# A change to a kernel

A Trainium2 kernel in Tile. Each change is traced through the code before it is run; then its result is given, and at the end why.

## The inputs

From the reference program:

~~~python
D_MODEL = 1024
BATCH = 1
SEQ = 1024
DEPTH = 1
N_MIXERS = 4
N_HEADS = 16
HEAD_DIM = D_MODEL // N_HEADS
BLOCK_Q = 128
CHUNK = 128
GMLP_GROUPS = 8
GMLP_DIM = D_MODEL
LORA_W = 64
LORA_A = 64
LORA_G = 128
N_EXPERTS = 16
N_GROUPS = 4
EXPERTS_PER_GROUP = N_EXPERTS // N_GROUPS
TOP_K = 2
D_EXPERT = 512
ALPHA = (2 * DEPTH) ** 0.25
BETA = (8 * DEPTH) ** -0.25
LN_EPS = 1e-5
GN_EPS = 64e-5
kernel_name = "hybrid_fox_gmlp_stickbreak_rwkv7_grouped_moe"
~~~

The reference program's inputs, by name, type and shape:

~~~text
x: float32 [1, 1024, 1024]
ln1_g: float32 [1, 1024]
ln1_b: float32 [1, 1024]
ln2_g: float32 [1, 1024]
ln2_b: float32 [1, 1024]
fox_w_in: float32 [1, 1024, 4112]
fox_b_f: float32 [1, 16]
fox_w_out: float32 [1, 1024, 1024]
gm_w_in: float32 [0, 1024, 2048]
gm_b_in: float32 [0, 2048]
gm_ln_g: float32 [0, 1024]
gm_ln_b: float32 [0, 1024]
gm_w_s: float32 [0, 8, 128, 128]
gm_b_s: float32 [0, 8, 128]
gm_w_out: float32 [0, 1024, 1024]
sb_w_in: float32 [0, 1024, 3072]
sb_w_out: float32 [0, 1024, 1024]
rw_mu: float32 [0, 6, 1024]
rw_w_rkv: float32 [0, 3, 1024, 1024]
rw_w0: float32 [0, 1024]
rw_w1: float32 [0, 1024, 64]
rw_w2: float32 [0, 64, 1024]
rw_a0: float32 [0, 1024]
rw_a1: float32 [0, 1024, 64]
rw_a2: float32 [0, 64, 1024]
rw_g1: float32 [0, 1024, 128]
rw_g2: float32 [0, 128, 1024]
rw_k_k: float32 [0, 1024]
rw_k_a: float32 [0, 1024]
rw_r_k: float32 [0, 16, 64]
rw_gn_g: float32 [0, 1024]
rw_gn_b: float32 [0, 1024]
rw_w_out: float32 [0, 1024, 1024]
router_w: float32 [1024, 16]
router_b: float32 [16]
moe_w_gate: float32 [1, 16, 1024, 512]
moe_w_up: float32 [1, 16, 1024, 512]
moe_w_down: float32 [1, 16, 512, 1024]
~~~

## The kernel

This version passes the check below. Parts that the changes do not touch are left out, as marked.

~~~python
import math
from contextlib import ExitStack
import numpy as np
import concourse.bass as bass
import concourse.bacc as bacc
import concourse.tile as tile
from concourse import mybir
from concourse.bass_utils import run_bass_kernel_spmd
F32 = mybir.dt.float32
F16 = mybir.dt.float16
BF16 = mybir.dt.bfloat16
I32 = mybir.dt.int32
AF = mybir.ActivationFunctionType
OP = mybir.AluOpType
AX = mybir.AxisListType.X
PSUM = bass.MemoryType.PSUM
DRAM = bass.MemoryType.DRAM
S, D, H, HD = 1024, 1024, 16, 64
NT, KT, NP = S // 128, D // 128, H // 2
E, DE, NG, EG = 16, 512, 4, 4
# ... lines 21 to 23 left out
WS = 64.0
RWS = 1.0 / WS
PS = 16384.0
VW = 2 * HD + 2
CW = (16.0, 2.0 ** -4, 2.0 ** -12)
BIG = 1e30
CAP = 160
CH = 128
NA, CA, TA = 1, 80, 5
GS = 1024.0
QG = 2
EARLY = ((12, 5), (13, 6))
FETCH = (0,0,1,2,3,5,7,7)
LASTF = 7
NORM = {3:(((0,"vv"),),),4:(((1,"av"),),((2,"av"),),),6:(((4,"av"),),),7:(((3,"vm"),),((5,"av"),),),9:(((7,"ap"),),),11:(((6,"av"),),)}
LASTN = "av,vv".split(",")
ORDER_AT = (5, 7)
PEX = False
NCJ = -(-(S - CAP) // CH)
REG = CAP + NCJ * CH
SLOTS = 2 * S + NA * CA
MAXCH = max(min((SLOTS - k * (CAP + 1)) // CH, k * (NCJ - 1)) + k for k in range(1, E + 1) if k * (CAP + 1) <= SLOTS)
NAMES = ["x", "ln1_g", "ln1_b", "ln2_g", "ln2_b", "fox_w_in", "fox_b_f", "fox_w_out",
         "router_w", "router_b", "moe_w_gate", "moe_w_up", "moe_w_down"]
def dram_ap(t, offset, ap):
    return bass.AP(tensor=t.tensor, offset=t.offset + offset, ap=ap)
class Kern:
    def __init__(self, tc, I, out):
        self.tc, self.nc, self.I, self.out = tc, tc.nc, I, out
        self.fill_q = []
    def split(self, h, l, src, scale, he):
        nc = self.nc
        if he == "act":
            nc.scalar.activation(h, src, AF.Copy, scale=scale)
        else:
            nc.gpsimd.tensor_scalar(h, src, scale, 1.0, op0=OP.mult, op1=OP.mult)
        nc.vector.scalar_tensor_tensor(l, src, scale, h, op0=OP.mult, op1=OP.subtract)
    def tr(self, out, in_):
        n = in_.shape[0]
        self.nc.tensor.transpose(out, in_, self.identf[:n, :n])
# ... lines 64 to 70 stand in the diff
    def flush(self):
        self.fill(1e9)
    def mm3(self, p, ah, al, bh, bl, first, last):
        nc = self.nc
        nc.tensor.matmul(p, ah, bh, start=first, stop=False)
        nc.tensor.matmul(p, ah, bl, start=False, stop=False)
        return nc.tensor.matmul(p, al, bh, start=False, stop=last)
    def consts(self, pool, tmp):
        nc = self.nc
        jp = tmp.tile([128, 128], I32, name="jp")
        nc.gpsimd.iota(jp, pattern=[[1, 128]], base=0, channel_multiplier=-1)
        self.identf = pool.tile([128, 128], F32, name="identf")
        nc.vector.tensor_scalar(self.identf, jp, 0.0, None, op0=OP.is_equal)
        self.identh = pool.tile([128, 128], F16, name="identh")
        nc.vector.tensor_copy(self.identh, self.identf)
        self.before = pool.tile([128, 128], BF16, name="before")
        nc.vector.tensor_scalar(self.before, jp, 0.0, None, op0=OP.is_gt)
        self.ones = pool.tile([128, 128], BF16, name="ones")
        nc.vector.memset(self.ones, 1.0)
    def front(self, pv, ps):
        nc, I = self.nc, self.I
        x = I["x"].rearrange("b s d -> (b s) d")
        w_k, xTh, xTl = self.w_k, self.xTh, self.xTl
        xr = {}
        def load_x(t):
            xr[t] = pv.tile([128, D], F32, name="xr", bufs=3)
            nc.sync.dma_start(xr[t], x[t * 128:(t + 1) * 128, :])
        wv0, wv1 = ((pv.tile([128, KT, 512], F16, name=f"wvh{i}"), pv.tile([128, KT, 512], F16, name=f"wvl{i}"))
                    for i in range(2))
        def load_wv(half, wv, he):
            for k, m in ((0,1),(1,1),(2,1),(3,1),(4,2),(6,2)) if half == 0 else ((0, 2), (2, 2), (4, 2), (6, 2)):
                r = pv.tile([128, 2, 512], F32, name="wvr", bufs=4)[:, :m, :]
                ks = slice(k, k + m)
                nc.sync.dma_start(r, w_k[:, ks, 2048 + half * 512:2048 + (half + 1) * 512])
                self.split(wv[0][:, ks, :], wv[1][:, ks, :], r, WS, he)
        def transp_x(t):
            ts = slice(t * 128, (t + 1) * 128)
            if t >= 2:
# ... lines 109 to 111 left out
                for i, x in enumerate((xTh, xTl)):
# ... lines 113 to 129 left out
        nc.sync.dma_start(wfr, w_k[:, :, 3072:3072 + H])
# ... lines 131 to 134 left out
        self.split(wfh, wfl, wfr, WS, "pool")
        pf = ps.tile([128, NT, H], F32, name="pf")
        for t in range(NT):
# ... lines 138 to 143 left out
            if t == 2:
                self.load_w(0)
# ... lines 146 to 149 left out
            ts = slice(t * 128, (t + 1) * 128)
# ... lines 151 to 169 left out
        for n, cdiv in enumerate((15, 13, 11, 9, 7, 5, 3)):
# ... lines 171 to 176 left out
        for t in range(NT):
            self.tr(pc[:, t // 4, (t % 4) * 128:(t % 4 + 1) * 128], lf[:, t, :])
        lfT = pv.tile([H, S], F32, name="lfT")
        nc.vector.tensor_copy(lfT, pc.rearrange("p a b -> p (a b)"))
        zeros = pv.tile([H, 1], F32, name="zeros")
        nc.gpsimd.memset(zeros, 0.0)
        cT = pv.tile([H, S], F32, name="cT")
        nc.vector.tensor_tensor_scan(cT, lfT, zeros.to_broadcast([H, S]), 0.0, op0=OP.add, op1=OP.add)
        cp = pv.tile([H, 3, S], F16, name="cp")
        r1, r2 = (pv.tile([H, S], F32, name=f"cr{n}", tag="xr", bufs=3) for n in range(2))
        nc.vector.tensor_scalar(cp[:, 0], cT, 1.0 / CW[0], None, op0=OP.mult)
        nc.vector.scalar_tensor_tensor(r1, cp[:, 0], -CW[0], cT, op0=OP.mult, op1=OP.add)
        nc.vector.tensor_scalar(cp[:, 1], r1, 1.0 / CW[1], None, op0=OP.mult)
        nc.vector.scalar_tensor_tensor(r2, cp[:, 1], -CW[1], r1, op0=OP.mult, op1=OP.add)
        nc.vector.tensor_scalar(cp[:, 2], r2, 1.0 / CW[2], None, op0=OP.mult)
        nc.sync.dma_start(self.c_d, cp)
        zt = pv.tile([128, D], F32, name="zt")
        nc.gpsimd.memset(zt, 0.0)
        nc.sync.dma_start(self.acc[S:, :], zt)
    def v_units(self, t, half, wv):
        nc = self.nc
        st = {}
        ts = slice(t * 128, (t + 1) * 128)
        def unit(k):
            if k == 0:
                st["p"] = self.psj.tile([128, 512], F32, name="pj", bufs=2)
            p = st["p"]
            self.mm3(p, self.xTh[:, k, ts], self.xTl[:, k, ts], wv[0][:, k, :], wv[1][:, k, :],
                     k == 0, k == KT - 1)
            if k == KT - 1:
                v = self.V[half][t].rearrange("p (a c) -> p a c", c=VW)
                p3 = p.rearrange("p (a c) -> p a c", c=64)
                vh, vl = v[:, :, :HD], v[:, :, HD + 2:]
                nc.gpsimd.memset(v[:, :, HD:HD + 2], 1.0)
                nc.scalar.activation(vh, p3, AF.Copy, scale=RWS)
# ... lines 212 to 228 stand in the diff
            c = self.c_d[2 * hp + j]
            self.nc.sync.dma_start(self.QB[hp % 2][o + 3:o + 6, j, :], c)
            self.nc.sync.dma_start(self.KX[hp % 2][o:o + 3, 2 * j + 1, :], c)
    def bias_rows(self):
        nc, wk = self.nc, self.wk
        w = wk.tile([3, 2, S], F16, name="cw", tag="s", bufs=3)
        for n, sign in enumerate((1.0, -1.0)):
            nc.gpsimd.memset(w[:, n, :], sign * CW[0])
            for m in (1, 2):
                nc.gpsimd.affine_select(w[:, n, :], w[:, n, :], pattern=[[0, S]], compare_op=OP.is_gt,
                                        fill=sign * CW[m], base=m, channel_multiplier=-1)
        self.QB = [wk.tile([128, 2, S], F16, name=f"qb{n}") for n in range(2)]
        self.KX = [wk.tile([128, 4, S], F16, name=f"kx{n}") for n in range(2)]
        for q, k in zip(self.QB, self.KX):
            for j in range(2):
                o = (1 - j) * 64
                nc.gpsimd.memset(q[o:o + 64, j, :], 0.0)
                nc.vector.memset(k[o:o + 64, 2 * j + 1, :], 0.0)
                nc.sync.dma_start(q[o:o + 3, j, :], w[:, 0, :])
                nc.sync.dma_start(k[o + 3:o + 6, 2 * j + 1, :], w[:, 1, :])
        self.identb = wk.tile([128, 128], BF16, name="identb")
        nc.vector.tensor_copy(self.identb, self.identf)
        self.mask = wk.tile([128, 128], BF16, name="mask")
        nc.vector.tensor_scalar(self.mask, self.before, BIG, None, op0=OP.mult)
    def proj_units(self, hp):
        nc, wk = self.nc, self.wk
        st = {}
        def unit(n, c, k):
            h, l = self.W[hp, n]
            cs = slice(c * 512, (c + 1) * 512)
            if k == 0:
                st["p"] = self.psj.tile([128, 512], F32, name="pj", bufs=2)
            p = st["p"]
            if n < 2:
                self.mm3(p, h[:, k, :], l[:, k, :], self.xTh[:, k, cs], self.xTl[:, k, cs],
                         k == 0, k == KT - 1)
            else:
                t = k // 2
                ts = slice(c * 512 + t * 128, c * 512 + (t + 1) * 128)
# ... lines 268 to 270 left out
            if k < KT - 1:
                return
            with self.tc.high_priority():
                evac(n, c, p, cs)
        def evac(n, c, p, cs):
            if n == 2:
                sg = self.SG[hp, c] = wk.tile([128, 512], F32, name="sg", bufs=3)
                nc.scalar.activation(sg, p, AF.Tanh, scale=0.5 * RWS)
                nc.gpsimd.tensor_scalar(sg, sg, 0.5, 0.5, op0=OP.mult, op1=OP.add)
                return
            if n == 0 and c == 0:
                self.QA[hp] = wk.tile([128, 2, S], F16, name="qa", bufs=2)
            sc = -RWS * HD ** -0.5 if n == 0 else RWS
            for j in range(2):
                a, o = (slice(h * 64, (h + 1) * 64) for h in (j, 1 - j))
                if n == 0:
                    hi = self.QA[hp][a, j, cs]
                    nc.scalar.activation(hi, p[a], AF.Copy, scale=sc)
                    nc.vector.scalar_tensor_tensor(self.QB[hp % 2][a, j, cs], p[a], sc, hi, op0=OP.mult, op1=OP.subtract)
                    nc.scalar.activation(self.QA[hp][o, j, cs], p[a], AF.Copy, scale=sc)
                else:
                    hi = self.KX[hp % 2][a, 2 * j:2 * j + 2, cs]
                    nc.scalar.activation(hi, p[a, None, :].to_broadcast([64, 2, 512]), AF.Copy, scale=sc)
                    nc.vector.scalar_tensor_tensor(self.KX[hp % 2][o, 2 * j, cs], p[a], sc, hi[:, 0, :], op0=OP.mult,
                                                   op1=OP.subtract)
        return [(0.66, lambda n=n, c=c, k=k: unit(n, c, k)) for n in range(3) for c in range(2)
                for k in range(KT)]
    def attn_s(self, hp, i, j, ps):
        nc, wk = self.nc, self.wk
        n = (i + 1) * 128
        qb = slice(i * 128, (i + 1) * 128)
        sp = ps.tile([128, S], F32, name="sp", bufs=2)
        for c in range((n + 511) // 512):
            ks = slice(512 * c, min(n, 512 * (c + 1)))
            nc.tensor.matmul(sp[:, ks], self.QA[hp][:, j, qb], self.KX[hp % 2][:, 2 * j, ks], start=True, stop=False)
            nc.tensor.matmul(sp[:, ks], self.QB[hp % 2][:, j, qb], self.KX[hp % 2][:, 2 * j + 1, ks], start=False,
# ... lines 307 to 313 stand in the diff
        nc.scalar.activation(hl[:, :n], s[:, :n], AF.Copy, scale=PS)
        nc.vector.scalar_tensor_tensor(hl[:, n:], s[:, :n], PS, hl[:, :n], op0=OP.mult, op1=OP.subtract)
        pT = wk.tile([128, 2 * NT, 128], F16, name="pT", bufs=5)[:, :2 * (i + 1), :]
        nc.sync.dma_start_transpose(pT, hl)
        return pT
    def attn_o(self, hp, i, j, pT, ps):
        nc, wk = self.nc, self.wk
        hd = 2 * hp + j
        nb = QG if hp < NP - 1 else 1
        if i % nb == 0 and j == 0:
            self.o_ps = ps.tile([128, QG, 2, HD + 1], F32, name="ops", bufs=2)
        V = self.V[hd // 8]
        vo = hd % 8 * VW
        vh, vl = slice(vo, vo + HD + 1), slice(vo + HD + 2, vo + VW)
        o = self.o_ps[:, i % nb, j, :]
        for b in range(i + 1):
            nc.tensor.matmul(o, pT[:, b, :], V[b][:, vh], start=(b == 0), stop=False)
            nc.tensor.matmul(o[:, :HD], pT[:, b, :], V[b][:, vl], start=False, stop=False)
            nc.tensor.matmul(o, pT[:, i + 1 + b, :], V[b][:, vh], start=False, stop=(b == i))
        if j == 0 or i % nb < nb - 1:
            return
        T = self.o_ps[:, :nb]
        r = wk.tile([128, QG, 2, 1], F32, name="ro", bufs=2)[:, :nb]
        nc.vector.reciprocal(r, T[:, :, :, HD:])
# ... lines 338 to 344 stand in the diff
        ts = slice((i + 1 - nb) * 128, (i + 1) * 128)
        def turn():
# ... lines 347 to 357 stand in the diff
        self.fill_q += self.proj_units(0)
        self.load_w(1)
        gates = 2 * KT
        step = (3 * gates * 0.66 + 0.195 * sum(range(1, NT + 1)) * 2) / per
        due = step
        ready = {}
        def start(n):
            if n < len(todo):
                hp = todo[n][0]
                if n % per == 0:
                    while len(self.fill_q) > gates:
                        self.fill(0.1)
# ... lines 370 to 376 stand in the diff
            start(n)
        for n, (hp, i, j) in enumerate(todo):
            if n == per * (NP - 1):
# ... lines 380 to 398 stand in the diff
        w1 = self.big.tile([128, 2, KT, 512], F16, name="wo1", tag="xTh")
        self.wo[1] = (w1[:, 0], w1[:, 1])
        for k in range(0, KT, 2):
            r = self.wk.tile([128, 2, 512], F32, name="wor", tag="qa", bufs=2)
            nc.sync.dma_start(r, self.wo_k[:, k:k + 2, 512:])
            self.split(w1[:, 0, k:k + 2, :], w1[:, 1, k:k + 2, :], r, WS, "act" if k % 4 else "pool")
        ring = self.big.tile([128, 4, D], F32, name="ring", tag="xTl")
        self.RES = {t: ring[:, t, :] for t in range(4)}
        self.XA = {}
        self.gb = [p2.tile([128, D], F32, name=f"gb{i}") for i in range(2)]
        for t, n in zip(self.gb, ("ln1_g", "ln1_b")):
            nc.sync.dma_start(t, dram_ap(I[n], 0, [[0, 128], [1, D]]))
        self.rw = p2.tile([128, KT, E], F32, name="rw", tag="xh", bufs=2)
        nc.sync.dma_start(self.rw, I["router_w"].rearrange("(k p) e -> p k e", p=128))
        self.rwh, self.rwl = (p2.tile([128, KT, E], F16, name=n) for n in ("rwh", "rwl"))
        self.split(self.rwh, self.rwl, self.rw, WS, "pool")
        self.rb = p2.tile([128, E], F32, name="rb")
        nc.sync.dma_start(self.rb, dram_ap(I["router_b"], 0, [[0, 128], [1, E]]))
        def io(name, n, pattern, base, cm=0, dt=F32):
            t = p2.tile([128, n], dt, name=name)
            nc.gpsimd.iota(t, pattern=pattern, base=base, channel_multiplier=cm,
                           allow_small_or_imprecise_dtypes=True)
            return t
        self.wdesc = io("wdesc", E, [[-1, E]], E)
        self.wasc = io("wasc", E, [[1, E]], 1)
        self.tokid = io("tokid", NT, [[128, NT]], 0, 1, F16)
        self.place = io("place", CAP, [[1, CAP]], 0, 0, F16)
        self.spare = io("spare", 1, [[0, 1]], S, 1)
        self.tg = p2.tile([128, NT, 2, 4], F16, name="tg")
        nc.gpsimd.memset(self.tg[:, :, :, 1], 1.0)
        nc.gpsimd.tensor_copy(self.tg[:, :, :, 0], self.tokid[:, :, None].to_broadcast([128, NT, 2]))
        self.oh = p2.tile([128, NT, 2, E], BF16, name="ohs")
        self.rank = p2.tile([128, NT, 2], F32, name="rank")
        self.asum = None
        self.LA, self.LG, self.idx, self.dst, self.gate, self.HH = {}, {}, {}, {}, {}, {}
    def load_wo0(self, k):
        nc = self.nc
# ... lines 436 to 444 stand in the diff
        cs = slice(c * 512, (c + 1) * 512)
        def unit(k):
            if k == 0:
                self.OP[t, c] = self.psj.tile([128, 512], F32, name="pj", bufs=2)
            p = self.OP[t, c]
            wh, wl = self.wo[c]
            self.mm3(p, self.oTh[:, k, ts], self.oTl[:, k, ts], wh[:, k, :], wl[:, k, :], k == 0, k == KT - 1)
            if k == KT - 1:
                xa = self.p2.tile([128, 512], F32, name="xh", bufs=2)
                nc.sync.dma_start(xa, self.I["x"][0, ts, cs])
                nc.vector.scalar_tensor_tensor(self.RES[t][:, cs], xa, ALPHA * WS, p, op0=OP.mult, op1=OP.add)
                if c == 1:
                    self.norm1(t)
                    tiles = range(TA) if t < TA else range(TA, NT)
                    self.logits(t, tiles)
                    if t == tiles[-1]:
                        self.route(tiles)
                    with self.tc.issue_after(self.exp.ins) if t == NT - 1 else ExitStack():
                        nc.scalar.activation(self.RES[t], self.RES[t], AF.Copy, scale=ALPHA)
                    (nc.scalar if t >= 6 else nc.sync).dma_start(self.acc[ts, :], self.RES[t])
        return [(0.66, lambda k=k: unit(k)) for k in range(KT)]
    def ln(self, res, eps, cut):
        nc, pool, (g, b) = self.nc, self.p2, self.gb
        st = pool.tile([128, 2, 6], F32, name="bst", bufs=2)
        for c in range(2):
            nc.vector.bn_stats(st[:, c, :], res[:, c * 512:(c + 1) * 512])
        mv = pool.tile([128, 2], F32, name="mv", bufs=2)
        nc.vector.bn_aggr(mv, st)
        mean = mv[:, 0:1]
        v, vh, y, a = (pool.tile([128, 1], F32, name=n, bufs=2) for n in ("lv", "lvh", "ly", "la"))
        nc.vector.tensor_scalar(v, mv[:, 1:2], eps, None, op0=OP.add)
        nc.vector.tensor_scalar(y.bitcast(I32), v.bitcast(I32), -0.5, float(0x5f3759df), op0=OP.mult, op1=OP.add)
        nc.vector.tensor_scalar(vh, v, -0.5, None, op0=OP.mult)
        nc.vector.scalar_tensor_tensor(res, res, mean, g, op0=OP.subtract, op1=OP.mult)
        for _ in range(3):
            nc.vector.scalar_tensor_tensor(a, y, vh, y, op0=OP.mult, op1=OP.mult)
# ... lines 481 to 483 left out
    def norm1(self, t):
        nc = self.nc
        res = self.RES[t]
        cut = [slice(0, D // 2), slice(D // 2, D)] if t >= 7 else [slice(0, D)]
        self.ln(res, EPS * WS * WS, cut)
        ts = slice(t * 128, (t + 1) * 128)
# ... lines 490 to 494 left out
    def logits(self, t, tiles):
        nc, ps = self.nc, self.psr
        if t == tiles[0]:
            self.PR = ps.tile([128, 2 * len(tiles) + 12, E], F32, name="pr", bufs=1)
# ... lines 499 to 510 left out
        for k in range(KT):
            self.exp_in = self.mm3(self.PR[:, t - tiles[0], :], hT[:, k, :], hT[:, KT + k, :], self.rwh[:, k, :], self.rwl[:, k, :],
                     k == 0, k == KT - 1)
    def route(self, tiles):
        nc, p2, ps = self.nc, self.p2b, self.psr
        nt, t0 = len(tiles), tiles[0]
# ... lines 517 to 538 left out
        V.reduce_max(gm, gs, axis=AX)
# ... lines 540 to 553 left out
        V.reduce_max(x1, f4(q1), axis=AX)
# ... lines 555 to 557 left out
        V.reduce_max(x2, f4(q2), axis=AX)
        V.tensor_tensor(oh[:, :, 1, :], f4(q2), x2.to_broadcast([128, nt, E]), op=OP.is_equal)
        prev = self.asum
        for n in range(nt):
            terms = [(prev, self.ones)] if prev is not None else []
            terms += [(oh[:, q, j, :], self.ones) for q in range(n) for j in range(2)] + [(oh[:, n, j, :], self.before) for j in range(2)]
            for k, (m, w) in enumerate(terms):
# ... lines 565 to 567 left out
        if 1:
            V.reduce_sum(ns, oh.rearrange("p t j e -> p e t j"), axis=mybir.AxisListType.XY)
            if prev is None:
# ... lines 571 to 576 left out
        V.reduce_sum(rank, pd, axis=AX)
# ... lines 578 to 582 left out
        for q in (0, 1, 2) if prev is None else (2,0,1):
# ... lines 584 to 589 left out
            if prev is None:
                self.LA[q] = p2.tile([128, E], F32, name=f"la{q}")
                V.tensor_copy(self.LA[q][:m, :ne], ll)
            else:
                self.idx[o] = p2.tile([128, E], I32, name=f"idx{q}")
                self.indexed = V.tensor_tensor(self.idx[o][:m, :ne], ll, self.LA[q][:m, :ne], op=OP.add)
        if prev is None:
            self.idxa = p2.tile([128, NA], I32, name="idxa")
            V.tensor_copy(self.idxa[:CA, :], self.LA[0][:CA, :NA])
        gsum, gr, pg = sm("gsum", (1,)), sm("gr", (1,)), sm("pd", (2, E))
        V.tensor_tensor(pg, oh, sc[:, :, None, :].to_broadcast([128, nt, 2, E]), op=OP.mult)
        V.reduce_sum(gg, pg, axis=AX)
        V.reduce_sum(gsum, gg, axis=AX)
# ... lines 603 to 612 left out
        for q in (0, 1, 2) if prev is None else (2,0,1):
# ... lines 614 to 619 left out
            if prev is None:
                self.LG[q] = p2.tile([128, 3, E], F32, name=f"lg{q}")
                V.tensor_copy(self.LG[q][:m, :, :ne], ll)
                if q == 0:
                    self.targets("a", CA, NA, self.LA[q], self.LG[q])
# ... lines 625 to 627 left out
    def targets(self, key, m, ne, idx, lg):
        nc, p2 = self.nc, self.p2b
        dst = self.dst[key] = p2.tile([128, ne], I32, name=f"dst{key}")
        gate = self.gate[key] = p2.tile([128, ne], F32, name=f"gate{key}")
# ... lines 632 to 647 left out
    def load_chunk(self, n):
# ... lines 649 to 660 left out
        for c in range(shape[1] // nk):
# ... lines 662 to 667 left out
            ks = slice(c * nk, (c + 1) * nk)
            nc.sync.dma_start(r, src[:, ks, :])
            self.sp_n += 1
            if e == NA:
                with self.tc.issue_after(self.exp.ins), self.tc.issue_after(self.indexed.ins):
                    self.split(h[:, ks, :], l[:, ks, :], r, WS, "act")
            else:
                with self.tc.issue_after(self.turned.ins) if e == 2 and 4 * kind + c >= 4 else ExitStack():
                    self.split(h[:, ks, :], l[:, ks, :], r, WS, ("act", "pool")[self.sp_n % 2 if e != 1 else 0])
# ... lines 677 to 683 left out
    def gather_first(self, xg):
# ... lines 685 to 688 left out
        nc.gpsimd.indirect_dma_start(
            out=xg[:n, :], out_offset=None, in_=self.hl_d[:TA * 128, :],
            in_offset=bass.IndirectOffsetOnAxis(ap=self.idxa[:n, e:e + 1], axis=0))
# ... lines 692 to 696 left out
    def gather(self, job):
# ... lines 698 to 700 left out
        for q, (o, n) in enumerate(self.parts(job)):
            xg = self.p3b.tile([128, 2 * D], F16, name=f"xg{q}", bufs=2)
            idx = self.idx[o]
            self.got = nc.gpsimd.indirect_dma_start(
                out=xg[:n, :], out_offset=None, in_=self.hl_d,
                in_offset=bass.IndirectOffsetOnAxis(ap=idx[:n, e:e + 1], axis=0))
            if n > 64 and e >= NA:
                nc.sync.dma_start_transpose(xT[:, :8, o - jo:o - jo + n], xg[:n, :8 * 128])
            for c in range(8 if n > 64 and e >= NA else 0, 2 * KT, 8):
# ... lines 710 to 712 left out
                self.turned = (nc.vector.tensor_copy if e >= NA else nc.scalar.copy)(xT[:, c:c + 8, o - jo:o - jo + n], p)
        self.XT[job] = xT
    def up_mm(self, gu, job, f):
# ... lines 716 to 719 left out
        fs = slice(f * 128, (f + 1) * 128)
        for q, (wh, wl) in enumerate(((gh, gl), (uh, ul))):
# ... lines 722 to 724 left out
    def up(self, job, f, ps):
# ... lines 726 to 730 left out
        fs = slice(f * 128, (f + 1) * 128)
        gu = ps.tile([128, 2, n], F32, name="gu", bufs=3)
        with self.tc.issue_after(self.exp_in.ins) if e < NA and jo == 0 and f >= 2 else ExitStack():
# ... lines 734 to 741 left out
    def down(self, job, ps):
# ... lines 743 to 750 left out
        if big:
            (o, n), = big
            mb = slice(o - jo, o - jo + n)
            p = ps.tile([128, 2, 512], F32, name="yp", bufs=1)
        first = job in self.JOBS[:NA]
        for cc in ((0,), (1,)) if end or first else ((0, 1),):
          with self.tc.issue_after(self.listed.ins) if first and 1 in cc else ExitStack():
            for f in range(FT) if big else ():
                for c in cc:
                    cs = slice(c * 512, (c + 1) * 512)
                    nc.tensor.matmul(p[:n, c, :], hh[:, f, mb], dh[:, f, cs], start=(f == 0), stop=False)
                    nc.tensor.matmul(p[:n, c, :], hh[:, f, mb], dl[:, f, cs], start=False, stop=False)
                for c in cc:
                    cs = slice(c * 512, (c + 1) * 512)
                    nc.tensor.matmul(p[:n, c, :], hl[:, f, mb], dh[:, f, cs], start=False, stop=(f == FT - 1))
          if 1:
            if big and 1 in cc:
                if last:
                    self.last_rows(job, o, n, [p[:n, c, :] for c in range(2)])
                else:
# ... lines 771 to 773 left out
                    with self.tc.issue_after(self.got.ins) if e < NA else ExitStack():
# ... lines 775 to 780 left out
    def down_small(self, job, o, n):
# ... lines 782 to 786 left out
        ms = slice(o - jo, o - jo + n)
        yT = self.YT[job] = p3b.tile([128, KT, n], F32, name="yT", bufs=1)
        if n > 32:
            p = self.psr.tile([128, KT, n], F32, name="yp2", tag="pr", bufs=1)
            for k in range(KT):
                ds = slice(k * 128, (k + 1) * 128)
# ... lines 793 to 795 left out
        else:
            p = self.psr.tile([128, KT, 2, n], F32, name="yp2", tag="pr", bufs=1)
            for k in range(KT):
                ds = slice(k * 128, (k + 1) * 128)
# ... lines 800 to 806 left out
    def key(self, job, o):
        return "a" if job in self.JOBS[:NA] else o
    def part_gate(self, job, o, n):
        return self.gate[self.key(job, o)][:n, job[0]:job[0] + 1]
    def add_rows(self, job, o, n, yr):
        self.nc.gpsimd.indirect_dma_start(
            out=self.acc, out_offset=bass.IndirectOffsetOnAxis(ap=self.dst[self.key(job, o)][:n, job[0]:job[0] + 1], axis=0),
            in_=yr[:n, :], in_offset=None, compute_op=OP.add)
    def rows(self, job):
        nc, p3b, ps = self.nc, self.p3b, self.psr
        for o, n in self.parts(job):
# ... lines 818 to 822 left out
            for c in range(2):
                p = ps.tile([64, 512], F32, name="yq", tag="tp", bufs=2)
                pq.append(p[:n, :])
# ... lines 826 to 834 left out
    def slots(self):
# ... lines 836 to 852 left out
        add = sm("add", [E])
        nc.gpsimd.iota(add, pattern=[[REG, E]], base=0, channel_multiplier=0, allow_small_or_imprecise_dtypes=True)
# ... lines 855 to 857 left out
        nc.vector.reduce_sum(su, pr, axis=AX)
# ... lines 859 to 886 left out
    def order(self):
# ... lines 888 to 892 left out
        V.reduce_max(x, q, axis=AX)
# ... lines 894 to 906 left out
        V.reduce_sum(pos, q, axis=AX)
# ... lines 908 to 920 left out
        self.R += [p2.tile([128, S], F16, name="ordR", tag="xh", bufs=2) for _ in range(2)]
        for n in range(NT):
            V.tensor_scalar(self.R[n], place, pos[:, n:n + 1], None, op0=OP.is_equal)
        here, late = po.tile([128, NT], F32, name="ordh"), po.tile([128, NT], F32, name="ordl")
        nc.gpsimd.iota(here, pattern=[[128, NT]], base=0, channel_multiplier=1, allow_small_or_imprecise_dtypes=True)
        V.tensor_scalar(late, here, inc[:, E - 2:E - 1], float(S), op0=OP.is_ge, op1=OP.mult)
        self.late = late
    def perm(self):
# ... lines 929 to 936 left out
        V.tensor_tensor(self.sidx, self.late, ll, op=OP.add)
    def room(self, i):
        if not self.ROOM:
            for t in (self.p2.tile([128, D], F32, name="fr", tag="hlr"), self.p2b.tile([128, D], F32, name="fr", tag="res"),
                      self.p2b.tile([128, D], F32, name="fr", tag="hT")):
                self.ROOM.append(t)
        if len(self.ROOM) <= i < 5:
            self.ROOM.append(self.p3b.tile([128, D], F32, name="fr", tag="xg0", bufs=2))
# ... lines 945 to 949 left out
    def behind(self):
        st = ExitStack()
        for ins in self.mark:
            st.enter_context(self.tc.issue_after(ins.ins))
        return st
    def fetch(self, idx, n, i):
        r = self.room(i)
        self.nc.gpsimd.indirect_dma_start(out=r[:n, :], out_offset=None, in_=self.acc[:S, :],
                                          in_offset=bass.IndirectOffsetOnAxis(ap=idx, axis=0))
        return r[:n, :]
    def put(self, idx, r):
        put = self.nc.gpsimd.indirect_dma_start(out=self.out, out_offset=bass.IndirectOffsetOnAxis(ap=idx, axis=0),
                                          in_=r, in_offset=None, bounds_check=S - 1, oob_is_err=False)
        self.tc.declare_no_dep(put.ins, group="out", reason="rows of their own")
        self.tc.add_to_no_dep_group("out", put.ins)
    def step(self, k):
# ... lines 966 to 968 left out
        if k == LASTF:
            job = self.JOBS[-1]
            self.AG = {o: self.fetch(self.idx[o][:n, job[0]:job[0] + 1], n, NT + q) for q, (o, n) in enumerate(self.parts(job))}
# ... lines 972 to 976 left out
    def last_rows(self, job, o, n, ps):
# ... lines 978 to 980 left out
        for c in range(2):
            cs = slice(c * 512, (c + 1) * 512)
# ... lines 983 to 986 left out
    def again_all(self):
# ... lines 988 to 991 left out
        with tc.For_i(0, k, 1):
            for o, r in self.LR.items():
                m = r.shape[0]
                nc.gpsimd.indirect_dma_start(out=self.acc, out_offset=bass.IndirectOffsetOnAxis(ap=self.dst[o][:m, e:e + 1], axis=0),
                                             in_=r, in_offset=None)
            self.overflow(n)
            with tc.tile_pool(name="py", bufs=1, side="right") as py:
                for t in range(NT):
                    ts = slice(t * 128, (t + 1) * 128)
# ... lines 1001 to 1004 left out
    def overflow(self, n):
        tc, nc, I, lst = self.tc, self.nc, self.I, self.lst
        with tc.tile_pool(name="po", bufs=1, side="right") as po, \
                tc.tile_pool(name="pso", bufs=1, space=PSUM) as ps:
            with tc.For_i(0, n, 1) as i:
# ... lines 1010 to 1014 left out
                off = po.tile([128, NT * 2], F32, name="ooff")
                nc.vector.tensor_scalar(off, self.pos, vs, None, op0=OP.subtract)
                R = po.tile([128, NT * 2, CH], F16, name="oR")
                pi = ps.tile([128, 4], F32, name="oidxp")
                for q in range(NT * 2):
                    nc.vector.tensor_scalar(R[:, q, :], self.place[:, :CH], off[:, q:q + 1], None, op0=OP.is_equal)
# ... lines 1021 to 1028 left out
                for kind, nm in enumerate(("moe_w_gate", "moe_w_up", "moe_w_down")):
# ... lines 1030 to 1032 left out
                    w.append(wt)
                xp = po.tile([128, 2 * D], F16, name="oxp")
                nc.gpsimd.indirect_dma_start(out=xp, out_offset=None, in_=self.hl_d,
                                             in_offset=bass.IndirectOffsetOnAxis(ap=idx[:, 0:1], axis=0))
# ... lines 1037 to 1067 left out
                nc.gpsimd.indirect_dma_start(out=self.acc, out_offset=bass.IndirectOffsetOnAxis(ap=dst[:, 0:1], axis=0),
                                             in_=y, in_offset=None, compute_op=OP.add)
    def norm2(self, po, group):
# ... lines 1071 to 1074 left out
        for q, (x, r, (st_on, on)) in enumerate(group):
            if st_on == "a":
                junk = r if r is not x else self.p2.tile([128, D], F16, name="fjunk", tag="xh", bufs=2)[:m, :]
                st = po.tile([128, 8], F32, name="fst", bufs=2)[:m]
                nc.scalar.activation(junk, x, AF.Copy, accum_out=st[:, 0:1])
                V.tensor_scalar(st[:, 1:2], st[:, 0:1], -1.0 / D, None, op0=OP.mult)
                V.tensor_scalar(mv[:, q, 0:1], st[:, 0:1], 1.0 / D, None, op0=OP.mult)
                for c in range(2):
                    cs = slice(c * (D // 2), (c + 1) * (D // 2))
                    nc.scalar.activation(junk[:, cs], x[:, cs], AF.Square, bias=st[:, 1:2], accum_out=st[:, 3 + c:4 + c])
                V.reduce_sum(st[:, 2:3], st[:, 3:5], axis=AX)
                V.tensor_scalar(mv[:, q, 1:2], st[:, 2:3], 1.0 / D, None, op0=OP.mult)
            else:
                bst = po.tile([128, 2, 6], F32, name="fbst", bufs=2)[:m]
                for c in range(2):
                    V.bn_stats(bst[:, c, :], x[:, c * 512:(c + 1) * 512])
                V.bn_aggr(mv[:, q, :], bst)
            if on != "p":
                V.scalar_tensor_tensor(r, x, mv[:, q, 0:1], gm, op0=OP.subtract, op1=OP.mult)
        V.tensor_scalar(v, mv[:, :, 1:2], EPS, None, op0=OP.add)
        V.tensor_scalar(y.bitcast(I32), v.bitcast(I32), -0.5, float(0x5f3759df), op0=OP.mult, op1=OP.add)
        V.tensor_scalar(v, v, -0.5, None, op0=OP.mult)
        for _ in range(3):
            V.tensor_tensor(a, y, v, op=OP.mult)
            V.tensor_tensor(a, a, y, op=OP.mult)
            V.scalar_tensor_tensor(y, a, 1.5, y, op0=OP.add, op1=OP.mult)
        for q, (x, r, (st_on, on)) in enumerate(group):
            if on == "v":
                V.scalar_tensor_tensor(r, r, y[:, q], bm, op0=OP.mult, op1=OP.add)
            elif on == "m":
                nc.scalar.activation(r, r, AF.Copy, scale=y[:, q])
                nc.gpsimd.tensor_tensor(r, r, bm, op=OP.add)
            else:
                V.scalar_tensor_tensor(a[:, q], mv[:, q, 0:1], -1.0, y[:, q], op0=OP.mult, op1=OP.mult)
                nc.scalar.activation(r, x, AF.Identity, scale=y[:, q], bias=a[:, q])
                nc.gpsimd.tensor_tensor(r, r, gm, op=OP.mult)
                nc.gpsimd.tensor_tensor(r, r, bm, op=OP.add)
    def run(self):
# ... lines 1113 to 1118 stand in the diff
        with ExitStack() as st:
            self.st = st
            dr = st.enter_context(tc.tile_pool(name="dr", bufs=1, space=DRAM))
            self.c_d = dr.tile([H, 3, S], F16, name="c_d")
            self.hl_d = dr.tile([S, 2 * D], F16, name="hl_d")
            self.acc = dr.tile([S + 128, D], F32, name="acc")
            keep = self.keep = st.enter_context(tc.tile_pool(name="keep", bufs=1, side="left"))
            st0 = st.enter_context(ExitStack())
            ot = st0.enter_context(tc.tile_pool(name="ot", bufs=1, side="right"))
            self.oTh = ot.tile([128, KT, S], F16, name="oTh")
            self.oTl = ot.tile([128, KT, S], F16, name="oTl")
            big = self.big = st0.enter_context(tc.tile_pool(name="big", bufs=1, side="right"))
            self.xTh = big.tile([128, KT, S], F16, name="xTh")
            self.xTl = big.tile([128, KT, S], F16, name="xTl")
            v0 = big.tile([128, NT, 8 * VW], F16, name="v0")
            v1 = [big.tile([128, 2, 8 * VW], F16, name=f"v1{c}") for c in range(NT // 2)]
            self.V = [[v0[:, t, :] for t in range(NT)], [v1[t // 2][:, t % 2, :] for t in range(NT)]]
            self.wp_guard = tc.tile_pool(name="wp", bufs=1, side="left")
            self.wp = self.wp_guard.__enter__()
            psj_g = tc.tile_pool(name="psj", bufs=1, space=PSUM, side="right")
            self.psj = psj_g.__enter__()
            with tc.tile_pool(name="pv", bufs=1, side="right") as pv, \
                    tc.tile_pool(name="ps1", bufs=1, space=PSUM) as ps:
                with tc.high_priority():
                    self.consts(keep, pv)
                self.front(pv, ps)
            with tc.tile_pool(name="wk", bufs=1, side="right", reuse_waits="tile") as self.wk, \
                    tc.tile_pool(name="ps2", bufs=1, space=PSUM, reuse_waits="tile") as ps:
                self.psr = ps
                self.pairs(ps)
            self.p2b = st.enter_context(tc.tile_pool(name="p2b", bufs=1, side="left", reuse_waits="tile"))
            p3a_g = tc.tile_pool(name="p3a", bufs=1, side="left", reuse_waits="tile")
            self.p3a = p3a_g.__enter__()
            with tc.tile_pool(name="ps3", bufs=1, space=PSUM, reuse_waits="tile") as self.psr:
                ring = [self.big.tile([128, D], F32, name=f"ring{c}", tag=f"v1{c}") for c in range(4)]
# ... lines 1154 to 1160 stand in the diff
                        self.load_chunk(t - 3)
                    if t == TA - 1:
                        self.pad()
                        self.gather_first(ring[3].bitcast(F16))
                psj_g.__exit__(None, None, None)
                st0.close()
                self.slots()
                p3b_g = tc.tile_pool(name="p3b", bufs=1, side="right", reuse_waits="tile")
                self.p3b = p3b_g.__enter__()
                with tc.tile_pool(name="ps4", bufs=1, space=PSUM, reuse_waits="tile") as ps:
                    jobs = self.JOBS
                    for q, job in enumerate(jobs):
                        nxt = jobs[q + 1] if q + 1 < len(jobs) else None
                        if nxt:
                            if q + 1 >= NA:
                                self.gather(nxt)
                                if q == 0:
                                    self.gotB = self.got
                            if 3 * nxt[0] not in self.MW:
                                for n in range(3):
                                    self.load_chunk(3 * nxt[0] + n)
                        last = q == len(jobs) - 1
                        if q == len(jobs) - 2:
                            for i, n in enumerate(("ln2_g", "ln2_b")):
                                self.gb[i] = self.p2.tile([128, D], F32, name=f"gb{i}")
                                with self.behind():
                                    nc.vector.memset(self.gb[i][:, 0:1], 0.0)
                                nc.sync.dma_start(self.gb[i], dram_ap(I[n], 0, [[0, 128], [1, D]]))
                        base = (q - len(jobs) + 2) * 7
                        self.step(base)
                        for f in range(q > 0, FT):
                            self.up(job, f, ps)
                            if f:
                                self.step(base + f)
                        if nxt:
                            self.up(nxt, 0, ps)
                            self.step(base + 4)
                        if 0 < q < len(jobs) - 1:
                            self.rows(jobs[q - 1])
                            self.step(base + 5)
                        self.down(job, ps)
                        if q >= len(jobs) - 2:
                            self.step(base + (4 if last else 6))
# ... lines 1204 to 1223 left out
~~~

## The check

Each version is built for the chip and then run in the instruction-level simulator with its race detector on. The run must end, and the outputs must be finite and agree with the reference within bounds. A version can fail by a data race, a semaphore race, a deadlock, NaN or inf, wrong values, a read of memory that it has not written, or a refusal by the build. The simulator fills memory that was never written with NaN and refuses most reads of bytes that still belong to an earlier tile. Tile gives a tile its slot at its first write; tiles of one tag take their slots in the order in which the code first writes them, while other ready work may be reordered; a deadlock over slots is found when the kernel is built.

## Change 1, to the kernel above

~~~diff
--- before.py
+++ after.py
@@ -64,7 +64,10 @@
     def fill(self, us):
         done = 0
         while us > done and self.fill_q:
-            c, f = self.fill_q.pop(0)
+            at = next((n for n, u in enumerate(self.fill_q) if len(u) < 3 or u[2] in self.turned[NP - 1]), None)
+            if at is None:
+                break
+            c, f = self.fill_q.pop(at)[:2]
             f()
             done += c
         return done
@@ -212,17 +215,29 @@
                 nc.vector.scalar_tensor_tensor(vl, p3, RWS, vh, op0=OP.mult, op1=OP.subtract)
         return [(0.66, lambda k=k: unit(k)) for k in range(KT)]
     QKG = [(0, 0), (1, 1024), (2, 3088)]
-    def load_w(self, hp):
+    def load_w(self, hp, step=None):
         nc = self.nc
+        at = 0
         for n, off in self.QKG:
             h = self.wp.tile([128, KT, 128], F16, name="wh", bufs=3)
             l = self.wp.tile([128, KT, 128], F16, name="wl", bufs=3)
+            self.W[hp, n] = (h, l)
             for c in range(2):
-                r = self.wp.tile([128, 4, 128], F32, name="wr", bufs=3)
-                ks = slice(4 * c, 4 * c + 4)
-                nc.sync.dma_start(r, self.w_k[:, ks, off + hp * 128:off + (hp + 1) * 128])
-                self.split(h[:, ks, :], l[:, ks, :], r, WS, "pool")
-            self.W[hp, n] = (h, l)
+                def load(n=n, off=off, c=c):
+                    r = self.wp.tile([128, 4, 128], F32, name="wr", bufs=3)
+                    ks = slice(4 * c, 4 * c + 4)
+                    nc.sync.dma_start(r, self.w_k[:, ks, off + hp * 128:off + (hp + 1) * 128])
+                    return self.W[hp, n][0][:, ks, :], self.W[hp, n][1][:, ks, :], r
+                if step is None:
+                    self.split(*load(), WS, "pool")
+                else:
+                    self.load_split(load, step + (0, 2, 6, 8, 11, 13)[at])
+                at += 1
+    def load_split(self, load, step):
+        def late(tiles):
+            with self.tc.issue_after(self.mn.ins), self.tc.issue_after(self.gated.ins):
+                self.split(*tiles, WS, "pool")
+        self.later.append((step - 4, lambda: self.later.append((step, lambda t=load(): late(t)))))
     def load_c(self, hp):
         for j in range(2):
             o = (1 - j) * 64
@@ -307,7 +322,7 @@
                              stop=ks.stop < n)
         nc.tensor.matmul(sp[:, n - 128:n], self.identb, self.mask, start=False, stop=True)
         mn = wk.tile([128, 1], F32, name="mn", bufs=4)
-        nc.vector.tensor_reduce(mn, sp[:, :n], axis=AX, op=OP.min)
+        self.mn = nc.vector.tensor_reduce(mn, sp[:, :n], axis=AX, op=OP.min)
         s = wk.tile([128, S], F32, name="s", bufs=3)
         nc.scalar.activation(s[:, :n], sp[:, :n], AF.Exp, scale=-1.0, bias=mn)
         hl = wk.tile([128, 2 * S], F16, name="hl", bufs=3)[:, :2 * n]
@@ -338,7 +353,7 @@
         x = wk.tile([128, QG, 2, HD], F32, name="ox", bufs=1)[:, :nb]
         nc.vector.tensor_tensor(x, T[:, :, :, :HD], r.to_broadcast([128, nb, 2, HD]), op=OP.mult)
         sg = self.SG[hp, i // 4].rearrange("p (a b c) -> p a b c", b=2, c=HD)[:, (i + 1 - nb) % 4:i % 4 + 1]
-        nc.gpsimd.tensor_tensor(x, x, sg, op=OP.mult)
+        self.gated = nc.gpsimd.tensor_tensor(x, x, sg, op=OP.mult)
         gh, gl = (wk.tile([128, QG, 2, HD], F16, name=f"g{n}", bufs=2)[:, :nb] for n in "hl")
         nc.scalar.activation(gh, x, AF.Copy)
         nc.gpsimd.tensor_tensor(gl, x, gh, op=OP.subtract)
@@ -347,11 +362,12 @@
             for g, oT in ((gh, self.oTh), (gl, self.oTl)):
                 nc.sync.dma_start_transpose(oT[:, hp, ts].rearrange("p (a b) -> p a b", b=128),
                                             g.rearrange("p a b c -> p (a b c)"))
-        self.turns.append((self.done + 2, turn))
+            self.turned[hp].add(i)
+        self.later.append((self.now + 2, turn))
     def pairs(self, ps):
         LA = 4
         self.bias_rows()
-        self.turns = []
+        self.later = []
         todo = [(hp, i, j) for hp in range(NP) for i in ((0,1,6,7,2,3,4,5) if hp < NP - 1 else range(NT)) for j in range(2)]
         per = len(todo) // NP
         self.load_c(0)
@@ -370,7 +386,7 @@
                     if hp + 1 < NP:
                         self.load_c(hp + 1)
                         if hp + 2 < NP:
-                            self.load_w(hp + 2)
+                            self.load_w(hp + 2, n - LA + 11)
                         self.fill_q += self.proj_units(hp + 1)
                 ready[n] = self.attn_s(*todo[n], ps)
         for n in range(LA):
@@ -380,19 +396,27 @@
                 self.flush()
                 self.wp_guard.__exit__(None, None, None)
                 self.mid_begin()
+                for t in range(4):
+                    self.fill_q += [u + (t,) if k == KT - 1 else u for k, u in enumerate(self.out_units(t, 0))]
+                step, due = 2.3, 0
             start(n + LA)
-            if n + LA < len(todo):
+            if n >= per * (NP - 1):
+                due += step - 0.085 * (i + 1) - (0.11 * (todo[n + LA][1] + 1) if n + LA < len(todo) else 0)
+                due -= self.fill(due)
+            elif n + LA < len(todo):
                 due += step - 0.085 * (i + 1) - 0.11 * (todo[n + LA][1] + 1)
                 due -= self.fill(due)
-            self.done = n
-            while self.turns and (self.turns[0][0] <= n or n > per * (NP - 1)):
-                self.turns.pop(0)[1]()
+            self.now = n
+            for at in sorted(self.later, key=lambda t: t[0]):
+                if at[0] <= n or n > per * (NP - 1):
+                    self.later.remove(at)
+                    at[1]()
             self.attn_o(hp, i, j, ready.pop(n), ps)
-            if hp in (4, 5) and i in (1, 4) and j == 0:
-                for k in range(2):
-                    self.load_wo0((hp - 4) * 4 + (i // 4) * 2 + k)
-        for _, f in self.turns:
-            f()
+            if hp in (4, 5) and n % 4 == 0:
+                self.load_wo0((n - 4 * per) // 4)
+        while self.later:
+            self.later.pop(0)[1]()
+        self.flush()
     def mid_begin(self):
         tc, nc, I = self.tc, self.nc, self.I
         p2 = self.p2 = self.st.enter_context(tc.tile_pool(name="p2", bufs=1, side="left", reuse_waits="tile"))
@@ -436,9 +460,11 @@
         if k == 0:
             w0 = self.big.tile([128, 2, KT, 512], F16, name="wo0", tag="v0")
             self.wo[0] = (w0[:, 0], w0[:, 1])
-        r = self.wp.tile([128, 512], F32, name="wr", bufs=3)
-        nc.sync.dma_start(r, self.wo_k[:, k, :512])
-        self.split(self.wo[0][0][:, k, :], self.wo[0][1][:, k, :], r, WS, "pool")
+        def load():
+            r = self.wp.tile([128, 512], F32, name="wr", bufs=3)
+            nc.sync.dma_start(r, self.wo_k[:, k, :512])
+            return self.wo[0][0][:, k, :], self.wo[0][1][:, k, :], r
+        self.load_split(load, self.now + 4)
     def out_units(self, t, c):
         nc = self.nc
         ts = slice(t * 128, (t + 1) * 128)
@@ -1113,6 +1139,7 @@
         tc, nc, I = self.tc, self.nc, self.I
         self.w_k = I["fox_w_in"].rearrange("a d c -> (a d) c").rearrange("(k p) c -> p k c", p=128)
         self.W, self.QA, self.SG = {}, {}, {}
+        self.turned = [set() for _ in range(NP)]
         self.wo, self.OP = [None, None], {}
         self.wo_k = I["fox_w_out"].rearrange("a (k p) c -> p (a k) c", p=128)
         self.LR, self.FR, self.ROOM, self.YT, self.p2b, self.MW, self.XG, self.XT, self.sp_n = {}, {}, [], {}, None, {}, {}, {}, 0
@@ -1154,7 +1181,7 @@
                 for t in range(4, NT):
                     self.RES[t] = ring[t - 4] if t < NT - 1 else self.p2b.tile([128, D], F32, name="res")
                 for t in range(NT):
-                    for c in range(2):
+                    for c in range(t < 4, 2):
                         for _, f in self.out_units(t, c):
                             f()
                     if t in (3, 4, 5):
~~~

### Trace

1. Hunks in order.
- `fill`: pops the first unit that has no tag or whose tag is in `self.turned[NP - 1]`.
- `load_w`, `load_split`: `wr` loads and Pool/Vector splits into `wh`/`wl` (3 slots each) may be deferred through `self.later`.
- `attn_s`, `attn_o`: keep `self.mn` (Vector) and `self.gated` (Pool).
- `turn`: records `i`; `self.turns` becomes `self.later`.
- `pairs`: passes `n - LA + 11`; queues `out_units(t, 0)` for t 0..3 at n = 112; new pacing; `load_wo0` every fourth step of hp 4 and 5; final drain and flush.
- `load_wo0`: deferred the same way.
- `run`: creates `self.turned`; the tail loop skips c = 0 for t < 4.

2. Names first. `self.turned` becomes a list of sets in `run`, before `front`. Later `gather` rebinds it to an instruction. Can `fill` then index an instruction? It subscripts only for a queued tuple of length 3, and `self.flush()` at the end of `pairs` must empty these (step 11). `load_chunk` reads `self.turned.ins` only for `e == 2` with `4 * kind + c >= 4`. The printed job loop gathers `nxt` before loading its chunks from `q + 1 >= NA`, so by then the name is an instruction. `self.now` is set in the loop before the `later` pass, `turn` and `load_wo0` use it. `self.mn` exists after the four first `start` calls; `self.gated` is first set by `attn_o` at n = 3 (i = 1, j = 1, nb = 2). The first deferred split is at n = 7, so both exist.

3. The `later` pass. `sorted(...)` makes a copy, so appends and removals inside are harmless. A tuple comparison in `remove` matches the same lambda. The outer lambda evaluates `load()` when it fires, since `t=load()` is the default of the inner lambda created then. `n`, `off`, `c` are bound as defaults; `hp` is an argument. Both stages fire, load at `step - 4`, split at `step`.

4. Are weights written before their readers are traced? Called in `start(16g)` at loop step 16g-4, `load_w(g+2, 16g+7)` gives splits at 16g+7, +9, +13, +15, +18, +20. The readers, `proj_units(g+2)`, are queued in `start(16(g+1))` at loop step 16g+12, behind at most 16 gate units. The pace is step = (31.68 + 14.04)/16 = 2.857, minus the attention cost, summing to 31.68 per 16 steps, which is 48 units; the queue gains 48, so no surplus `due` builds from an empty queue. At no more than 2.66 per step, 16 gate units (10.56) need about four steps: q reads begin at or after about 16g+15, later than +9. k reads come after 32 units (21.1), at least seven steps: 16g+19 or later, after +15. Gate reads follow 48 units; at the latest the drain in `start` leaves 16 gates for the next period, and even at the maximal rate 31.7 needs eleven steps: 16g+23, after +20. First trip g = 0: W[2] splits 7..20, q reads from about 16. Last, g = 5: W[7] splits 87, 89, 93, 95, 98, 100; q reads from about 96 on. Each reader follows its writer.

5. Does the wp pool close with a load pending? The last W[7] split is at 100, and `wp_guard.__exit__` runs at 112 after a flush. `load_wo0` runs for n = 64, 68, ..., 92, k = 0..7. Its first stage has step n, appended after that pass, so the load fires at n+1 and the split at n+4; the last split is at 96. All eight k columns of wo0 are filled before any out unit at 112. The `v0` slot needs hp 0..3 finished; n = 64 is hp 4, after all attention of hp 3 was traced.

6. Slots of `wr`, three. W[6] loads at 67, 69, 73, 75, 78, 80 and splits at 71, 73, 77, 79, 82, 84; wo loads at 65, 69, 73, 77, 81 and splits at 68, 72, 76, 80, 84. At 69 three are live (two W, one wo). At 73 the order by step is wo load (72), C load, then B split: B, wo, C, three. At 78: D, wo, E. At 80, with F load before wo split: E, wo, F. At 81: E, F, wo; at 83: F, wo, A'. Never a fourth before a split is traced.

7. Could the ordering edges make a cycle? `issue_after(self.mn.ins)` touches only the Vector part, `issue_after(self.gated.ins)` only the Pool part. Splits wait for older instructions; attention does not wait for a split except through W of its own or an earlier pair. W[2,0] shares a slot with W[1,0], whose last q units may be traced after the split at 7. Those PE units need only W[1], xTh/xTl and `pj`; they do not depend on the split of W[2], and the split sits unscheduled until release while other ready Pool work proceeds. `mn` at that time is `attn_s(11)` of pair 0. At the split at 20, `mn` belongs to pair 1, fed by W[1]. No edge returns.

8. Early out units. At n = 112, `flush` finishes proj gates of pair 7, then `mid_begin` defines `p2`, `ring`, `wo[1]`, `RES`. Units k = 0..6 read oT of pairs 0..6 for t 0..3. Pair 6 visits i as 0,1,6,7,2,3,4,5; groups (0,1) end at n = 99 and (2,3) at 107, with turns at 101 and 109. Both precede 112; the late group (4,5), turned at 113, is not read. Unit k = 7 reads pair 7 and carries tag t; pair 7 has nb = 1, so `add(i)` adds exactly t. Untagged units cannot read an unwritten oT.

9. Can skipping open three `pj` groups on two slots? n = 112: due 2.3-0.085-0.33 = 1.885, three units; 113: three; 114: three. That is t0 k0..6 and t1 k0, k1. `attn_o(7,0,1)` ends at 113, and its turn fires at 114 since n > 112. At 115 the first eligible unit is t0 k7. t1 continues: k2 at 115, k3..k5 at 116, k6 and k7 at 117; i = 1 ended at 115 and turned at 116. Tiles t2 and t3 turn at 118 and 120. At most two groups are open, each in its own bank with its own `start` at k = 0, so the Trainium skill's (PSUM) rule about two open groups clearing each other's bits in one bank is not touched.

10. Operands at k = 7: `xa` in p2 tag `xh` (2 KB, two slots, the first held by `rw` until its split), one PSUM input `p` with SBUF `xa`, fp32 output to `RES[t][:, 0:512]` in `ring`. The PSUM page of the Trainium skill allows one PSUM tensor input on VectorE. `ring` takes the `xTl` slot, whose projection readers were flushed. c == 0 skips norm1. The tail runs `range(True, 2)`, only c = 1, then norm1 reads both halves; t ≥ 4 runs both. No half is missing or doubled.

11. The end: the last turn (n = 127) is popped by `while self.later`, then `flush` can take every remaining unit because tags 0..3 are present; the queue is empty before `gather` rebinds `self.turned`. The `todo[n + LA]` index is guarded. The infinite-loop risk in `while len(self.fill_q) > gates` needs tagged units, which exist only after the last such call at loop step 108.

12. Weighing: no fault was met. The riskiest new access is the deferred write of W[hp, n] against projection matmuls; it is closed by `step + (0, 2, 6, 8, 11, 13)[at]` against the paced queue with 16 gate units ahead. Next is the early k = 7 matmul, closed by `u[2] in self.turned[NP - 1]`. The remaining doubt is slot scheduling under the new order edges. The forecast is a pass.

Verdict before the run: it passes the check (chance of passing: 87 in 100).

### Result

The version passed the check. It also gave the right result on a Trainium2 chip.

## Why change 1 passed

A near version read memory that it had not written, or went out of bounds:

~~~text
RuntimeError: Attempt to read data for sbuf tensor oTh_66 (id: 6) accessed memory that's uninitialized
~~~

From that version to this one:

~~~diff
--- before.py
+++ after.py
@@ -65,5 +65,8 @@
         done = 0
         while us > done and self.fill_q:
-            c, f = self.fill_q.pop(0)
+            at = next((n for n, u in enumerate(self.fill_q) if len(u) < 3 or u[2] in self.turned[NP - 1]), None)
+            if at is None:
+                break
+            c, f = self.fill_q.pop(at)[:2]
             f()
             done += c
@@ -360,4 +363,5 @@
                 nc.sync.dma_start_transpose(oT[:, hp, ts].rearrange("p (a b) -> p a b", b=128),
                                             g.rearrange("p a b c -> p (a b c)"))
+            self.turned[hp].add(i)
         self.later.append((self.now + 2, turn))
     def pairs(self, ps):
@@ -393,6 +397,7 @@
                 self.wp_guard.__exit__(None, None, None)
                 self.mid_begin()
-                self.fill_q += [u for t in range(4) for u in self.out_units(t, 0)]
-                step = 2.3
+                for t in range(4):
+                    self.fill_q += [u + (t,) if k == KT - 1 else u for k, u in enumerate(self.out_units(t, 0))]
+                step, due = 2.3, 0
             start(n + LA)
             if n >= per * (NP - 1):
@@ -410,7 +415,7 @@
             if hp in (4, 5) and n % 4 == 0:
                 self.load_wo0((n - 4 * per) // 4)
-        self.flush()
         while self.later:
             self.later.pop(0)[1]()
+        self.flush()
     def mid_begin(self):
         tc, nc, I = self.tc, self.nc, self.I
@@ -1135,4 +1140,5 @@
         self.w_k = I["fox_w_in"].rearrange("a d c -> (a d) c").rearrange("(k p) c -> p k c", p=128)
         self.W, self.QA, self.SG = {}, {}, {}
+        self.turned = [set() for _ in range(NP)]
         self.wo, self.OP = [None, None], {}
         self.wo_k = I["fox_w_out"].rearrange("a (k p) c -> p (a k) c", p=128)
~~~

It most easily breaks at the k = 7 unit of the early output projection. That unit reads the `oTh` and `oTl` columns of pair 7, which only pair 7's `turn` transposes write. In code order the read must follow that write, since Tile makes a read wait for a write only if the read is traced after it.

The line that keeps it right is in `fill`: `len(u) < 3 or u[2] in self.turned[NP - 1]`. The k = 7 unit carries tag t, and `self.turned[hp].add(i)` adds t after the transposes are traced. With nb = 1 for pair 7, each `turn` covers exactly tile i.

By the pacing, nine units fit in steps 112 to 114, while the turn of i = 0 fires in the pass of step 114, after that step's `fill`. A plain `pop(0)` would therefore take t0's k = 7, the eighth unit, first. That is recounted with `due` at 0, not run; the near version carries `due` over, but an overshoot is less than one unit of 0.66, so at least eight units still fit.

The near version queued untagged units. Its message, "accessed memory that's uninitialized" on `oTh_66`, fits that read. The message names no instruction, but for tiles 0 to 3 the columns of pairs 0 to 6 are written by step 109, which leaves pair 7. The near version also ran `self.flush()` before draining `self.later`; here the order is reversed. Tags 0 to 3 are added by step 120 in either order, so this line does not decide the fault. The rule comes from the check and the message.

The trace in hindsight. The forecast was right. Steps 8 and 9 decided it: untagged k = 0..6 read only columns of tiles 0 to 3, whose turns in pairs 0 to 6 came by 109, and t0's k = 7 waits until 115. The recount gives the same units per step (3, 3, 3, 2, 3, 2 for 112 to 117) and the same split steps, 87 to 100 for W[7]. Step 2's claim about `load_chunk` leans partly on left-out lines for `e`, and step 7's freedom from a slot cycle rests on how Tile schedules other ready work. The pass settles that doubt for the build, and the deferred weight splits for the simulator. The stated correct chip run covers this version's output.

To carry over. When work is moved into a paced queue ahead of its producers, trace each queued read to the step at which its write is traced, and check that the final drain issues the remaining producers before flushing the readers.
